# A change to a kernel

A Trainium2 kernel in raw Bass. Each change is traced through the code before it is run; then its result is given, and at the end why.

## The inputs

From the reference program:

~~~python
D_MODEL = 2048
BATCH = 1
SEQ = 256
DEPTH = 1
DEC_BATCH = 8
DEC_SEQ = 4
PAST_LEN = 2048
PAGE_SIZE = 128
N_HEADS = 16
N_KV_HEADS = 4
HEAD_DIM = 64
Q_GROUP = N_HEADS // N_KV_HEADS
ATTN_WIDTH = N_HEADS * HEAD_DIM
KV_WIDTH = N_KV_HEADS * HEAD_DIM
WINDOW = 128
ATTN_BLOCK = 128
ROPE_THETA = 10000.0
POOL_WINDOWS = (2, 4, 8, 16)
N_POOL_GROUPS = 4
POOL_WIDTH = D_MODEL // 2
POOL_GROUP = POOL_WIDTH // N_POOL_GROUPS
POOL_OUT_GROUP = D_MODEL // N_POOL_GROUPS
POOL_HIST = max(POOL_WINDOWS) - 1
IN_WIDTH = ATTN_WIDTH + 2 * KV_WIDTH + POOL_WIDTH + 2 * D_MODEL
PEER_HEADS = 8
N_KEYS = 128
N_EXPERTS = N_KEYS * N_KEYS
D_KEY = 256
HALF_KEY = D_KEY // 2
PEER_TOPK = 16
PEER_CHUNK = 128
ALPHA = (2.0 * DEPTH) ** 0.25
BETA = (8.0 * DEPTH) ** -0.25
LN_EPS = 1e-5
NEG_INF = -1e30
kernel_name = 'hybrid_pool_swa_peer_decode_step'
_drawn_inputs = setup_inputs
def setup_inputs(seed: int = 0) -> dict:
    key = jax.random.key(seed)
    ks = jax.random.split(key, 24)
    f32 = jnp.float32
    buf = min(WINDOW, PAST_LEN)
    nrm = lambda k, shape, scale: jax.random.normal(k, shape, f32) * scale
    return {
        'x_prompt': nrm(ks[0], (BATCH, SEQ, D_MODEL), 1.0),
        'x_sample': nrm(ks[1], (DEC_BATCH, DEC_SEQ, D_MODEL), 1.0),
        'cache_k': nrm(ks[2], (DEC_BATCH, buf, N_KV_HEADS, HEAD_DIM), 1.0),
        'cache_v': nrm(ks[3], (DEC_BATCH, buf, N_KV_HEADS, HEAD_DIM), 1.0),
        'state_pool': nrm(ks[4], (DEC_BATCH, POOL_HIST, POOL_WIDTH), 1.0),
        'w_in': nrm(ks[5], (D_MODEL, IN_WIDTH), D_MODEL ** -0.5),
        'b_in': nrm(ks[6], (IN_WIDTH,), 0.02),
        'attn_sinks': nrm(ks[7], (N_HEADS,), 0.5),
        'w_attn_br': nrm(ks[8], (ATTN_WIDTH, D_MODEL), ATTN_WIDTH ** -0.5),
        'w_pool': nrm(ks[9], (N_POOL_GROUPS, POOL_GROUP, POOL_OUT_GROUP), POOL_GROUP ** -0.5),
        'pool_scale': 1.0 + nrm(ks[10], (N_POOL_GROUPS, POOL_OUT_GROUP), 0.1),
        'w_out': nrm(ks[11], (D_MODEL, D_MODEL), BETA * D_MODEL ** -0.5),
        'ln1_g': 1.0 + nrm(ks[12], (D_MODEL,), 0.02),
        'ln1_b': nrm(ks[13], (D_MODEL,), 0.02),
        'w_query': nrm(ks[14], (D_MODEL, PEER_HEADS * D_KEY), D_MODEL ** -0.5),
        'sub_keys': nrm(ks[15], (PEER_HEADS, 2, N_KEYS, HALF_KEY), HALF_KEY ** -0.5),
        'peer_u': nrm(ks[16], (N_EXPERTS, D_MODEL), D_MODEL ** -0.5),
        'peer_v': nrm(ks[17], (N_EXPERTS, D_MODEL), BETA),
        'ln2_g': 1.0 + nrm(ks[18], (D_MODEL,), 0.02),
        'ln2_b': nrm(ks[19], (D_MODEL,), 0.02),
    }
def setup_inputs(seed=0):
    import zlib
    import numpy as np
    out = dict(_drawn_inputs(seed))
    spreads = {}
    factors = {'b_in': 2.763, 'attn_sinks': 8.0, 'ln2_g': 2.841, 'ln2_b': 2.912}
    for name, (base, spread) in spreads.items():
        noise = np.random.default_rng([zlib.crc32(name.encode()), seed]).standard_normal(out[name].shape)
        drawn = base * np.exp(spread * noise) if base else spread * noise
        out[name] = __import__('jax').numpy.asarray(drawn.astype(out[name].dtype))
    for name, factor in factors.items():
        out[name] = (out[name] * factor).astype(out[name].dtype)
    return out
~~~

## The kernel

This version passes the check below. Parts that the changes do not touch are left out, as marked.

~~~python
from contextlib import ExitStack
import numpy as np
import concourse.bass as bass
from concourse import mybir
F32 = mybir.dt.float32
F32R = mybir.dt.float32r
U32 = mybir.dt.uint32
ALU = mybir.AluOpType
ACT = mybir.ActivationFunctionType
AX_X = mybir.AxisListType.X
P = 128
D = 2048
SEQ = 256
DB, DS = 8, 4
NS = DB * DS
T = SEQ + NS
PAST = 2048
HEADS, KVH, HD = 16, 4, 64
QG = HEADS // KVH
AW, KW = HEADS * HD, KVH * HD
WIN = 128
# ... lines 22 to 24 left out
PH, NK, HK, TOPK = 8, 128, 128, 16
# ... lines 26 to 29 left out
KT = D // P
HU = KT * P // 2
CH = 3
NHALF = 2 * PH
PHASES = {"u": (8, 1), "kv": (4, 1), "q": (8, 1), "gates": (32, 1), "pool": (2, 8), "attn": (8, 2),
          "out": (16, 1), "query": (16, 1), "peer_u": (128, 1), "peer_v": (128, 2)}
UNIT0, OUT0 = {}, {}
_u = _o = 0
for _name, (_n, _k) in PHASES.items():
    UNIT0[_name], OUT0[_name] = _u, _o
    _u += _n
    _o += _n * _k
UNITS = _u
ACT_EV0 = {"u": 0, "kv": 8, "q": 12, "gates": 20, "query": 52, "peer_u": 68}
# ... lines 44 to 50 stand in the diff
TOKS = T // (WITH * 8)
TG = TOKS * 8
CONST = {}
_c = 0
for _name, _n in (("ident", 128), ("cos", T), ("sin", T), ("mask", 2 * WIN), ("smask", WIN + NS),
                  ("ratio", PG * 16), ("iota", 128)):
    CONST[_name] = (_c, _c + _n)
    _c += _n
CONSTS = _c
VEC = {}
# ... lines 61 to 89 left out
class Tally:
    def __init__(self, sem):
        self.sem, self.base, self.k = sem, 0, 0
    def inc(self, instruction):
        instruction.then_inc(self.sem, 1)
        self.k += 1
        return self.base + self.k
    def start(self, i, per):
        self.saved, self.per = self.k, per
        self.base, self.k = self.saved + i * per, 0
    def stop(self, n):
        assert self.k == self.per, (self.k, self.per)
        self.base, self.k = 0, self.saved + n * self.per
def layer(nc, xT, w_in, w_pool, w_attn, w_out, w_query, keysT, peer_u, peer_v, vecs, consts,
# ... lines 104 to 106 left out
    with ctx:
        def sb(name, shape, dt=F32):
            return ctx.enter_context(nc.sbuf_tensor(name, shape, dt))
        def sem(name):
            return ctx.enter_context(nc.semaphore(name))
        a_dram = nc.dram_tensor("gelu_scratch", (2 * BLOCKS, P, 4 * T), F32, kind="Internal").ap()
        g_dram = nc.dram_tensor("gate_scratch", (BLOCKS, P, WITH, 8 * TG), F32, kind="Internal").ap()
        raw = sb("raw", [P, 2, KT * P])
        wh = sb("w_hi", [P, 2, KT * P], F32R)
        wl = sb("w_lo", [P, 2, KT * P], F32R)
        R = sb("R", [P, KT, T])
        bh = sb("b_hi", [P, KT, T], F32R)
        bl = sb("b_lo", [P, KT, T], F32R)
        vec = sb("vec", [P, VECS])
        cst = sb("cst", [P, CONSTS])
        ones = sb("ones", [P, P])
        tiny = sb("tiny", [P, 3])
        with (nc.sbuf_tensor("g_stage", [P, 2, P, TG], F32) as gs,
              nc.sbuf_tensor("gate_T", [P, T], F32) as gT,
              nc.sbuf_tensor("gate_hi", [P, T], F32R) as gh,
              nc.sbuf_tensor("gate_lo", [P, T], F32R) as gl):
# ... lines 128 to 133 stand in the diff
            pass
        F = sb("F", [P, (212863 - 4 * (6 * KT * P + 5 * KT * T + VECS + CONSTS + P)) // 4 - 64])
        def carve(off, *shape):
            n = int(np.prod(shape))
            assert off + n <= F.shape[1], (off, shape, F.shape)
            ap = F[:, off:off + n]
            names = "abcd"[:len(shape)]
            if len(shape) > 1:
                ap = ap.rearrange(f"p ({' '.join(names)}) -> p {' '.join(names)}",
                                  **dict(zip(names, shape)))
            return ap, off + n
        GG, o_front = carve(0, 32, T)
        UP, o = carve(o_front, 8, 16 + SEQ)
        US, o = carve(o, 8, DB, 20)
        PT = []
        for _ in range(2):
# ... lines 150 to 158 left out
        QD = R[:, 12:16, :].rearrange("p a t -> p (a t)")[:, 0:2 * DB * 64].rearrange(
            "p (h b n) -> p h b n", h=2, b=DB)
        RT[1], _ = carve(o_front + 8 * (16 + SEQ) + 8 * DB * 20, 4, T)
        KC, o = carve(o_front, 2, DB, P)
        VC, o = carve(o, DB, KW)
        CS, o2 = carve(o_front + 2 * DB * P + DB * KW, 4, P)
        SM, o2 = carve(o2, 4, 2 * WIN)
        VN, o2 = carve(o2, 2, KW)
        VS, o2 = carve(o2, KW)
        SX, o2 = carve(o2, 4, 8)
        QW, o2 = carve(o2, 2, QG, NS)
        PS, o = carve(o_front, 2, 4, P)
        QS, o = carve(o, 2, T)
        SP_, o = carve(o, 4, 2 * WIN)
# ... lines 173 to 181 stand in the diff
        CV, o = carve(o, CH, PH, TOPK)
        CI, o = carve(o, CH, PH, TOPK)
        LS, o = carve(o, CH, TOPK * TOPK)
        LV, o = carve(o, CH, TOPK)
        LI, o = carve(o, CH, TOPK)
        X1, o = carve(o, CH, PH, TOPK)
        X2, o = carve(o, CH, PH, TOPK)
        GA, o = carve(o, CH, PH, TOPK)
        I1, o = carve(o, CH, PH, TOPK)
        I2, o = carve(o, CH, PH, TOPK)
        CS1, o = carve(o, CH, PH, 1)
        E4, _ = carve(o, PH * TOPK, TOPK)
        AB, o_ab = carve(o_st, 2, 8, T)
# ... lines 195 to 199 left out
        ps = ctx.enter_context(nc.psum_tensor("ps", [P, 8, 512], F32))
        SB4 = ps[:, 2:6, :]
        TB = ps[:, 6, :]
        OB = ps[:, 7, :]
        LNP = (OB[:, 0:T], ps[:, 2, 0:T])
# ... lines 205 to 210 left out
        loaded = [sem(f"half_loaded_{n}") for n in range(4)]
        hi_ready, lo_ready = sem("hi_ready"), sem("lo_ready")
        outs_done = sem("outs_done")
        ev_act, ev_dve = sem("evicted_by_act"), sem("evicted_by_dve")
        x_loaded = [sem(f"x_loaded_{n}") for n in range(4)]
        vec_in = sem("vec_in")
        x_hi, x_lo = sem("x_hi_ready"), sem("x_lo_ready")
        consts_in, caches_in, state_in, keys_in, x_again = (
            sem(n) for n in ("consts_in", "caches_in", "state_in", "keys_in", "x_again"))
        d_split, k_rope, q_rope = sem("pooled_split"), sem("k_rotated"), sem("q_rotated")
        q_side = sem("sample_q_side_by_side")
        dve = sem("dve_order")
        v_turned, v_copied = sem("v_turned"), sem("v_copied")
        sc_cache, sc_copied, sc_turned = sem("s_cache_scores"), sem("s_scores_copied"), sem("s_scores_turned")
        s_sm, s_exp, s_prob = sem("s_shifted"), sem("s_exp"), sem("s_probs")
        s_pt, s_ptc, s_pv, s_oh, s_ol = (sem(n) for n in (
            "s_probs_turned", "s_probs_copied", "s_pv", "s_o_hi", "s_o_lo"))
        h_q, h_scores, h_masked, h_sm, h_exp, h_prob = (sem(n) for n in (
            "h_q_staged", "h_scores", "h_masked", "h_shifted", "h_exp", "h_probs"))
        h_pt, h_ptc, h_pv, h_oh, h_ol = (sem(n) for n in (
            "h_probs_turned", "h_probs_copied", "h_pv", "h_o_hi", "h_o_lo"))
        m_split = sem("merged_split")
        ln_pe, ln_dve, n_aff, n_hi, n_lo = (sem(n) for n in (
            "ln_pe", "ln_dve", "ln_scaled", "h_hi", "h_lo"))
        n_full, y_affine = sem("h_ready"), sem("y_affine_by_dve")
# ... lines 236 to 241 stand in the diff
        oh_ready, g_ev, g_stored = sem("onehots_ready"), sem("gates_evicted"), sem("gates_stored")
        a_stored = [sem("gelu_stored_0"), sem("gelu_stored_1")]
        blk_in = [sem("block_in_0"), sem("block_in_1")]
        act_ready, y_init = sem("gated_ready"), sem("y_init")
        stored, u_stored, kv_stored = sem("outputs_stored"), sem("u_stored"), sem("kv_stored")
        ones_set = sem("ones_set")
        block = ctx.enter_context(nc.Block())
        def bc(ap, axis, n):
            a = ap.unsqueeze(axis)
            shape = list(a.shape)
            shape[axis] = n
            return a.broadcast_to(shape)
        def block_piece(sp, b, s, n, i=None):
            if n < 2:
                dst, src = AB[:, s, 4 * n:4 * n + 4, :].rearrange("p e t -> p (e t)"), \
                    a_dram[bass.ds(2 * b + n, 1)].rearrange("a p n -> p (a n)")
            else:
                w = slice(0, 5) if n == 2 else slice(5, WITH)
                dst, src = GB[:, s, w, :], g_dram[bass.ds(b, 1), :, w, :].rearrange("a p w n -> p (a w) n")
            if n == 0 and i is not None:
                sp.wait_ge(act_ready, 8 * (2 * i + s + 1))
                for m in range(2):
                    sp.wait_ge(a_stored[m], 16 * (2 * i + s + 3) + 1)
            sp.dma_start(dst, src).then_inc(blk_in[s], 16)
        def gate_bank(j, t):
            return ps[:, 2 + 2 * (j % 2) + t // 2, 256 * (t % 2):256 * (t % 2) + 256].rearrange(
# ... lines 268 to 275 left out
        def norm_first(ve, own, link, n, done, take):
# ... lines 277 to 285 left out
            def add(i, mark):
# ... lines 287 to 294 left out
            ve.tensor_tensor(SQ[:, 0], R[:, 0, :], R[:, 1, :], ALU.add).then_inc(ln_dve, 1)
# ... lines 296 to 317 left out
            ve.tensor_tensor(SUMS[:, :, 0], SUMS[:, :, 0], SUMS[:, :, 1], ALU.add).then_inc(ln_dve, 1)
# ... lines 319 to 323 left out
        def norm_last(ve, link, n):
# ... lines 325 to 327 left out
            def centre(e):
                ve.tensor_tensor(R[:, e, :], R[:, e, :], MEAN, ALU.subtract).then_inc(ln_centred, 1)
            def affine(e):
                if n == 0:
                    ve.wait_ge(n_hi, e + 1)
                    g, b, done = V("g1"), V("b1"), n_full
                else:
                    ve.wait_ge(n_aff, KT + e + 1)
# ... lines 336 to 364 left out
        def norm_pool(pool, n):
            pool.wait_ge(ln_mean, n + 1)
            for p in POOL_PAIRS[n]:
                r = R[:, 2 * p:2 * p + 2, :]
                pool.tensor_tensor(r, r, bc(MEAN, 1, 2), ALU.subtract).then_inc(ln_pcentred, 1)
# ... lines 370 to 382 left out
        def values(pe, c, probs):
            for g in range(KVH):
                r = slice(64 * (g % 2), 64 * (g % 2) + 64)
                out = HO[c][r, P * (g // 2):P * (g // 2) + P]
                for kb, pr in enumerate(probs):
                    last = pe.matmul(out, VN[:, kb, g * HD:g * HD + HD], pr[:, g, :],
# ... lines 389 to 391 left out
        def _(sp):
            def load(src, u0, i, j):
                for h in range(2):
                    sp.wait_ge(lo_ready, 2 * (u0 + j) + h - 3 + i * 4)
                    sp.dma_start(raw[:, j % 2, h * HU:h * HU + HU], src[:, h * HU:h * HU + HU])\
                        .then_inc(loaded[2 * (j % 2) + h], 16)
            def stream(src, u0, n, first=0):
                with sp.Fori(0, n // 2) as i:
                    for j in range(2):
                        load(src[first + 2 * i + j], u0, i, j)
            for n in range(4):
                sp.dma_start(R[:, 4 * n:4 * n + 4, :], xT[:, 4 * n:4 * n + 4, :]).then_inc(x_loaded[n], 16)
                if n in (0, 1):
                    for j in range(2):
                        sp.dma_start(raw[:, j, n * HU:n * HU + HU], w_in[j, :, n * HU:n * HU + HU])\
                            .then_inc(loaded[2 * j + n], 16)
            sp.dma_start(vec[:, :], vecs).then_inc(vec_in, 16)
            sp.wait_ge(lo_ready, 3)
            stream(w_in, 2, 2, first=2)
            sp.dma_start(cst[:, :], consts).then_inc(consts_in, 16)
            sp.dma_start(UP[:, :, 0:16], stT[:, 0:8, 0:16]).then_inc(state_in, 16)
            sp.dma_start(US[:, :, :, 0:16], stT[:, :, 16:16 + DB * 16].rearrange("p a (b s) -> p a b s", b=DB))\
                .then_inc(state_in, 16)
            stream(w_in, 4, 20, first=4)
            sp.wait_ge(d_split, PG)
            sp.wait_ge(u_stored, 32)
            sp.wait_ge(q_rope, 1)
            sp.dma_start(KC, kcT).then_inc(caches_in, 16)
            sp.dma_start(VC, vc).then_inc(caches_in, 16)
            stream(w_in, 24, 28, first=24)
            for n in range(2):
                load(w_pool[n], UNIT0["pool"], 0, n)
            stream(w_attn, UNIT0["attn"], 8)
# ... lines 425 to 434 stand in the diff
            for n in range(2):
                sp.wait_ge(a_stored[n], 33)
            for j in range(8):
                load(peer_u[(BLOCKS - 1) * 8 + j], UNIT0["peer_u"] + (BLOCKS - 1) * 8, 0, j)
                block_piece(sp, j // 4, j // 4, j % 4)
            with sp.Fori(0, BLOCKS // 2 - 1) as i:
                for s in range(2):
                    for j in range(8):
                        load(peer_v[16 * i + 8 * s + j], UNIT0["peer_v"] + 8 * s, 8 * i, j)
                        if j < 4:
                            block_piece(sp, 2 * i + s + 2, s, j, i)
            stream(peer_v, UNIT0["peer_v"] + 112, 16, first=112)
            for e in range(0, KT, 2):
                if e < AFFINE[1]:
                    sp.wait_ge(y_normed, e + 2)
                else:
                    sp.wait_ge(y_affine, e + 2 - AFFINE[1])
                sp.dma_start(yT[:, e:e + 2, :], R[:, e:e + 2, :]).then_inc(stored, 16)
            sp.wait_ge(stored, 16 * (3 + KT // 2))
        @block.gpsimd
        def _(pool):
            def lower_half(j, h, mark):
                pool.wait_ge(hi_ready, mark)
                s = slice(h * HU, h * HU + HU)
                pool.tensor_tensor(wl[:, j, s], raw[:, j, s], wh[:, j, s].bitcast(F32),
                                   ALU.subtract).then_inc(lo_ready, 1)
# ... lines 461 to 472 left out
            for e in range(0, KT, 2):
                pool.wait_ge(n_full, e + 2)
                pool.tensor_tensor(bl[:, e:e + 2, :], R[:, e:e + 2, :], bh[:, e:e + 2, :].bitcast(F32),
                                   ALU.subtract).then_inc(n_lo, 1)
# ... lines 477 to 481 left out
        def _(act):
            def hi(phase, i, j):
                units, per = PHASES[phase]
                act.wait_ge(outs_done, OUT0[phase] + (i + j) * per + 1)
                k = (j + 1) % 2
                for h in range(2):
                    act.wait_ge(loaded[2 * k + h], 16 * (UNIT0[phase] // 2 + (j + 1) // 2 + 1) + i * 8)
                    s = slice(h * HU, h * HU + HU)
                    act.activation(wh[:, k, s], raw[:, k, s], ACT.Copy).then_inc(hi_ready, 1)
            def wait_out(phase, n):
                act.wait_ge(outs_done, OUT0[phase] + n + 2)
# ... lines 493 to 500 left out
            for n in range(4):
                act.wait_ge(x_loaded[n], 16)
                act.activation(ah[:, 4 * n:4 * n + 4, :], R[:, 4 * n:4 * n + 4, :], ACT.Copy).then_inc(x_hi, 1)
                if n in (0, 1):
                    for j in range(2):
                        act.wait_ge(loaded[2 * j + n], 16)
                        s = slice(n * HU, n * HU + HU)
                        act.activation(wh[:, j, s], raw[:, j, s], ACT.Copy).then_inc(hi_ready, 1)
            act.wait_ge(vec_in, 16)
            def ev_u(i, j):
# ... lines 511 to 513 left out
                act.activation(US[:, bass.ds(i + j, 1), :, 16:20].rearrange("p a b s -> p (a b) s"),
                               ps[:, j, SEQ:T].rearrange("p (b s) -> p b s", b=DB),
                               ACT.Identity, bias=bias).then_inc(ev_act, 1)
# ... lines 517 to 520 left out
            act.wait_ge(ev_act, 8)
            act.dma_start(uT, UP[:, :, 16 + SEQ - HIST:]).then_inc(u_stored, 16)
            act.dma_start(us, US[:, :, :, 16:20]).then_inc(u_stored, 16)
            act.wait_ge(x_lo, 4)
            def ev_kv(i, j):
                wait_out("kv", i + j)
                act.activation(R[:, bass.ds(8 + i + j, 1), :], ps[:, j:j + 1, 0:T], ACT.Identity,
                               bias=V("b_in")[:, bass.ds(8 + i + j, 1)]).then_inc(ev_act, 1)
            def ev_q(i, j):
                wait_out("q", i + j)
                act.activation(R[:, bass.ds(i + j, 1), :], ps[:, j:j + 1, 0:T], ACT.Identity,
                               bias=V("b_in")[:, bass.ds(12 + i + j, 1)]).then_inc(ev_act, 1)
            def ev_gate(i, j):
                wait_out("gates", i + j)
                act.activation(GG[:, bass.ds(i + j, 1), :], ps[:, j % 2:j % 2 + 1, 0:T], ACT.Sigmoid,
                               bias=V("b_in")[:, bass.ds(20 + i + j, 1)]).then_inc(ev_act, 1)
# ... lines 537 to 541 left out
            for j in range(SAMPLE_UNITS):
                if j == 0:
                    act.wait_ge(v_turned, 1)
                    act.wait_ge(d_split, PG)
                    act.activation(VN, TB.rearrange("p (a b) -> p a b", a=2), ACT.Copy).then_inc(v_copied, 1)
                    act.activation(VS[0:NS, :], OB[0:NS, 0:KW], ACT.Copy).then_inc(v_copied, 1)
# ... lines 548 to 551 left out
                if j == 5:
                    act.wait_ge(s_sm, 2)
                    act.activation(SM[:, :, 0:WIN + NS], SM[:, :, 0:WIN + NS], ACT.Exp).then_inc(s_exp, 1)
                    act.activation(SX[:, 1, 0:4], SX[:, 1, 0:4], ACT.Exp).then_inc(s_exp, 1)
                if j == 6:
                    act.wait_ge(s_pt, 1)
                    act.activation(CS, TB.rearrange("p (a b) -> p a b", a=4), ACT.Copy).then_inc(s_ptc, 1)
                    act.activation(SM[0:NS, 0:2, :].rearrange("p a b -> p (a b)"),
                                   ps[0:NS, 2, :], ACT.Copy).then_inc(s_ptc, 1)
                hi("gates", 0, j)
                if j == 7:
                    act.wait_ge(s_pv, 1)
                    for odd in range(2):
                        act.activation(own_rows(bh, odd), own_cols(odd), ACT.Copy).then_inc(s_oh, 1)
# ... lines 566 to 570 left out
            with act.Fori(0, QG) as m:
                first = SAMPLE_UNITS + HEAD_UNITS * m
                for j in range(HEAD_UNITS):
# ... lines 574 to 580 left out
                    if j in (3, 4, 5):
# ... lines 582 to 584 left out
                        act.activation(dst, TB.rearrange("p (a b) -> p a b", a=4), ACT.Copy).then_inc(h_ptc, 1)
                    hi("gates", first, j)
                    if j == 5:
                        attn_out(m, 0)
                    ev_gate(first, j)
# ... lines 590 to 592 left out
            act.dma_start(st_shift, st_nat[:, DS:, :]).then_inc(stored, 16)
            for j in range(2):
                hi("pool", 0, j)
            units("attn", 8, 0, lambda i, j: None)
            units("out", 16, 0, lambda i, j: None)
            hi("query", 0, 0)
            norm_act(act, 0)
            for e in range(KT):
                act.wait_ge(n_aff, e + 1)
                g, b = V("g1")[:, e:e + 1], V("b1")[:, e:e + 1]
# ... lines 603 to 612 stand in the diff
                if j % 4 == 0:
                    act.wait_ge(a_stored[j // 4], 16 * i + 1)
                act.activation(ST[:, j // 4, j % 4, :], ps[:, j % 2, 0:T], ACT.Gelu).then_inc(ev_act, 1)
            def store_half(i, half):
                act.wait_ge(ev_act, ACT_EV0["peer_u"] + 8 * i + 4 * half + 4)
                act.dma_start(a_dram[2 * i + half], ST[:, half, :, :].rearrange("p e t -> p (e t)"))\
                    .then_inc(a_stored[half], 16)
            def store_gates(w, n):
                if n == 0:
                    act.wait_ge(g_ev, 8 * w + 9)
                    act.wait_ge(g_stored, 64 * w + 65)
                act.dma_start(g_dram[4 * n:4 * n + 4, :, bass.ds(w, 1), :].rearrange("b p w n -> p b (w n)"),
                              gs[:, bass.ds(w % 2, 1), 32 * n:32 * n + 32, :].rearrange(
# ... lines 626 to 635 left out
            act.wait_ge(sc_ev, NHALF + 2)
            with act.Fori(0, BEFORE - 1) as i:
# ... lines 638 to 652 left out
            for e in range(AFFINE[1]):
                act.wait_ge(n_aff, KT + e + 1)
# ... lines 655 to 657 left out
        def _(ve):
            own = Tally(dve)
            def link(instruction):
                ve.wait_ge(dve, own.inc(instruction))
# ... lines 662 to 666 left out
            for n in range(4):
                ve.wait_ge(x_hi, n + 1)
                s = slice(4 * n, 4 * n + 4)
                ve.tensor_tensor(al[:, s, :], R[:, s, :], ah[:, s, :].bitcast(F32), ALU.subtract).then_inc(x_lo, 1)
            ve.wait_ge(ev_act, 8)
# ... lines 672 to 674 left out
            for g in range(PG):
                t = slice(2 * g, 2 * g + 2)
                src = (UP[:, t], US[:, t])
                for level in range(g + 1):
                    step = 1 << level
# ... lines 680 to 689 left out
                for k in range(2):
                    last = ve.scalar_tensor_tensor(
# ... lines 692 to 695 left out
                ve.tensor_tensor(bl[:, t, :], PD, bh[:, t, :].bitcast(F32), ALU.subtract).then_inc(d_split, 1)
                ve.wait_ge(d_split, g + 1)
            def rope(a, b, t0, t1, n, done):
# ... lines 699 to 704 left out
                last = ve.tensor_tensor(b, b, t1, ALU.add)
                last.then_inc(done, 1)
            ve.wait_ge(ev_act, 12)
            rope(K2[:, 0:1], K2[:, 1:2], RT[0][:, 0:1], RT[1][:, 0:1], 1, k_rope)
            ve.wait_ge(ev_act, 20)
# ... lines 710 to 712 left out
            def softmax(buf, n, sink, x, shifted):
                link(ve.tensor_reduce(SX[:, 0, x], buf[:, :, 0:n], AX_X, ALU.max))
                link(ve.tensor_tensor(SX[:, 0, x], SX[:, 0, x], sink, ALU.max))
                ve.tensor_tensor(SX[:, 1, x], sink, SX[:, 0, x], ALU.subtract).then_inc(shifted, 1)
# ... lines 717 to 732 left out
            for half in range(2):
                last = ve.tensor_copy(QW[:, half], qp[:, half, :, SEQ:T])
            last.then_inc(q_side, 1)
            def join_halves(dst, src):
                for g in range(KVH):
                    for half in range(2):
                        to = 64 * (g % 2) + 32 * half
                        last = ve.tensor_copy(dst[to:to + 32, g // 2:g // 2 + 1, :], src(slice(32 * g, 32 * g + 32), half))
# ... lines 741 to 757 left out
            with ve.Fori(0, QG) as m:
# ... lines 759 to 768 left out
                join_halves(QS, lambda r, half: R[r, bass.ds(2 * m + 2 + half, 1), :]).then_inc(h_q, 1)
                for c, n in ((0, WIN), (1, 2 * WIN)):
                    divide(SM if c == 0 else SP_, n, slice(4 * c, 4 * c + 4), h_exp, 4 * m + 2 * c + 2, h_prob)
                for c in range(2):
                    ve.wait_ge(h_oh, 2 * m + c + 1)
                    ve.tensor_tensor(o_tiles(bl, m, c), HO[c].rearrange("p (a b) -> p a b", a=2),
                                     o_tiles(bh, m, c).bitcast(F32), ALU.subtract).then_inc(h_ol, 1)
                own.stop(QG)
            for o in range(16):
                ve.wait_ge(outs_done, OUT0["pool"] + o + 2)
                ve.scalar_tensor_tensor(out=GG[:, o, :], in0=ps[:, o % 2, 0:T], scalar=V("scale")[:, o:o + 1],
                                        in1=GG[:, o, :], op0=ALU.mult, op1=ALU.mult).then_inc(ev_dve, 1)
            ve.wait_ge(ev_dve, 16)
            with ve.Fori(0, 8) as i:
                own.start(i, 2 * 2)
                for j in range(2):
                    o = 2 * i + j
                    ve.wait_ge(outs_done, OUT0["attn"] + o + 2)
                    ve.tensor_tensor(GG[:, bass.ds(16 + o, 1), :], ps[:, j:j + 1, 0:T],
                                     GG[:, bass.ds(16 + o, 1), :], ALU.mult).then_inc(ev_dve, 1)
                    ve.wait_ge(ev_dve, DVE_EV0["attn"] + o + 1)
                    link(ve.tensor_tensor(GG[:, bass.ds(o, 1), :], GG[:, bass.ds(16 + o, 1), :],
                                          GG[:, bass.ds(o, 1), :], ALU.add))
                    link(ve.tensor_copy(ah[:, bass.ds(o, 1), :], GG[:, bass.ds(o, 1), :]))
                    ve.tensor_tensor(al[:, bass.ds(o, 1), :], GG[:, bass.ds(o, 1), :],
                                     ah[:, bass.ds(o, 1), :].bitcast(F32), ALU.subtract).then_inc(m_split, 1)
                own.stop(8)
            ve.wait_ge(x_again, 16)
            def take_out(i, j):
                o = 2 * i + j
                r = R[:, bass.ds(o, 1), :] if not isinstance(i, int) else R[:, o:o + 1, :]
# ... lines 800 to 820 stand in the diff
                ve.tensor_copy(tiny[:, 1:2], tiny[:, 0:1])
            def top16(scores, best, index):
                def stage(make):
                    for c in range(CH):
                        mark = own.inc(make(c))
                    return mark
                hold(stage(lambda c: ve.max(best[c][:, 0:8], scores[c])))
                hold(stage(lambda c: ve.max_index(index[c][:, 0:8], best[c][:, 0:8], scores[c])))
                hold(stage(lambda c: ve.match_replace(scores[c], best[c][:, 0:8], scores[c], -3.0e38)))
                hold(stage(lambda c: ve.max(best[c][:, 8:16], scores[c])))
                ve.wait_ge(dve, stage(lambda c: ve.max_index(index[c][:, 8:16], best[c][:, 8:16], scores[c])))
            with ve.Fori(0, NHALF) as i:
                own.start(i, 1 + 15)
                hold(own.inc(ve.tensor_copy(LS[:, :, 0:P],
                                            SC[:, :, bass.ds(i, 1), :].rearrange("p c a n -> p c (a n)"))))
                top16([LS[:, c, 0:P] for c in range(CH)], [LV[:, c, :] for c in range(CH)],
                      [LI[:, c, :].bitcast(U32) for c in range(CH)])
                ve.tensor_copy(TV[:, :, bass.ds(i, 1), :].rearrange("p c a n -> p c (a n)"), LV)
                ve.tensor_copy(TI[:, :, bass.ds(i, 1), :].rearrange("p c a n -> p c (a n)"),
                               LI.bitcast(U32)).then_inc(r_idx, 1)
                ve.wait_ge(r_idx, i + 1)
                own.stop(NHALF)
            with ve.Fori(0, PH) as h:
                own.start(h, CH + 15)
                for c in range(CH):
                    a = TV[:, c, bass.ds(2 * h, 1), :].rearrange("p a n -> p (a n)")
                    b = TV[:, c, bass.ds(2 * h + 1, 1), :].rearrange("p a n -> p (a n)")
                    mark = own.inc(ve.tensor_tensor(LS[:, c, :].rearrange("p (a b) -> p a b", a=16),
# ... lines 849 to 855 left out
                ve.wait_ge(r_idx, NHALF + h + 1)
# ... lines 857 to 867 left out
            for c in range(CH):
                for half, (x, out) in enumerate(((X1, I1), (X2, I2))):
                    e4 = E4.rearrange("p (h k) j -> p h k j", h=PH)
                    ks = bc(bc(iota16, 1, PH), 2, TOPK)
# ... lines 872 to 880 left out
            for n, dst in enumerate((I1T, I2T, gT[:, :])):
                ve.wait_ge(r_pe, NHALF + n + 1)
# ... lines 883 to 886 left out
            with ve.Fori(0, WITH) as i:
                own.start(i, 8)
                for j in range(8):
                    n = 8 * i + j
                    ve.wait_ge(r_pe, NHALF + 3 + n - 1)
                    for t in range(TOKS):
                        tok = bass.ds(TG * i + TOKS * j + t, 1)
                        ve.tensor_scalar(OH[:, j % 2, 0, t, :], iota, I2T[:, tok], None, ALU.is_equal)
                        for half, g in enumerate((gh, gl)):
                            last = ve.tensor_scalar(OH[:, j % 2, 1 + half, t, :], iota, I1T[:, tok],
                                                    g[:, tok].bitcast(F32), ALU.is_equal, ALU.mult)
                    last.then_inc(oh_ready, 1)
                    ve.wait_ge(r_pe, NHALF + 3 + n + 1)
# ... lines 900 to 903 left out
                    ve.tensor_tensor(gs[:, bass.ds(i % 2, 1), :, TOKS * j:TOKS * j + TOKS].rearrange(
                                         "p a e t -> p t (a e)"), both[:, :, 0, :], GS, ALU.add).then_inc(g_ev, 1)
                own.stop(WITH)
            def gate(s, e):
# ... lines 908 to 911 left out
                ve.tensor_tensor(al[:, 8 * s + e, :], AB[:, s, e, :], ah[:, 8 * s + e, :].bitcast(F32),
                                 ALU.subtract).then_inc(act_ready, 1)
            def take(o, j, i):
                ve.wait_ge(outs_done, OUT0["peer_v"] + i + o + 2)
                ve.tensor_tensor(R[:, j, :], R[:, j, :], ps[:, o % 2, 0:T], ALU.add).then_inc(ev_dve, 1)
# ... lines 917 to 921 left out
            def v_block(i, s):
                ve.wait_ge(blk_in[1 - s], 64 * (i + s + 1))
                ve.wait_ge(outs_done, OUT0["peer_v"] + 32 * i + 16 * s + 1)
# ... lines 925 to 934 left out
            def take_last(i, j):
                o = 2 * i + j
                r = R[:, bass.ds(o, 1), :] if not isinstance(i, int) else R[:, o:o + 1, :]
                ve.wait_ge(outs_done, OUT0["peer_v"] + 16 * (BLOCKS - 1) + o + 2)
                ve.tensor_tensor(r, r, ps[:, j:j + 1, 0:T], ALU.add).then_inc(ev_dve, 1)
# ... lines 940 to 943 left out
        def _(pe):
            def product(bank, slot, tiles, mh, ml, u, m_wait=None):
                out = ps[:, bank, 0:T]
                for n, (t, k) in enumerate(tiles):
                    w = wh[:, slot, t * P:t * P + P]
                    if t % 8 == 0:
                        pe.wait_ge(hi_ready, 2 * u + t // 8 + 1)
                    if m_wait and n % m_wait[1] == 0:
                        pe.wait_ge(m_wait[0], n // m_wait[1] + 1)
                    pe.matmul(out, w, mh(k), start=(n == 0), stop=False)
                    pe.matmul(out, w, ml(k), start=False, stop=False)
                for n, (t, k) in enumerate(tiles):
                    if t % 8 == 0:
                        pe.wait_ge(lo_ready, 2 * u + t // 8 + 1)
                    last = pe.matmul(out, wl[:, slot, t * P:t * P + P], mh(k), start=False,
                                     stop=(n == len(tiles) - 1))
                last.then_inc(outs_done, 1)
            def a_op(t):
                return lambda k: t[:, k, :]
            FULL = [(k, k) for k in range(KT)]
            def unit(phase, evicted, ev0, i, j, mh, ml, m_wait=None):
                pe.wait_ge(evicted, ev0 + i + j - 1)
                product(j % 2, j % 2, FULL, mh, ml, UNIT0[phase] + i + j, m_wait)
            def units(phase, n, first, evicted, ev0, t, step=2):
                with pe.Fori(0, n // step) as i:
                    for j in range(step):
                        unit(phase, evicted, ev0, first + step * i, j, a_op(t[0]), a_op(t[1]))
# ... lines 971 to 1002 stand in the diff
            def gate_unit(first, j):
                unit("gates", ev_act, ACT_EV0["gates"], first, j, a_op(ah), a_op(al))
            pe.wait_ge(ev_act, 12)
            pe.wait_ge(consts_in, 16)
            for c in range(2):
                for v in range(2):
                    pe.transpose(TB[:, (2 * c + v) * P:(2 * c + v + 1) * P], V2[:, v, c * P:c * P + P], ident)
            for v in range(2):
                last = pe.transpose(OB[0:NS, v * P:v * P + P], V2[:, v, SEQ:T], ident)
            last.then_inc(v_turned, 1)
            for j in range(SAMPLE_UNITS):
                if j == 3:
                    pe.wait_ge(q_side, 1)
                    pe.wait_ge(caches_in, 32)
                    for b in range(DB):
                        out = ps[:, 2, :].rearrange("p (n b i) -> p n b i", n=HEADS, b=DB)[:, :, b, :]
                        for half in range(2):
                            last = pe.matmul(out, KC[:, half, b, :], QD[:, half, b, :],
                                             start=(half == 0), stop=(half == 1))
                    last.then_inc(sc_cache, 1)
                if j == 4:
# ... lines 1024 to 1027 left out
                    for half in range(2):
                        for g in range(KVH):
                            r = slice(32 * g, 32 * g + 32)
                            last = pe.matmul(SB4[:, g, 256:256 + NS], QW[r, half].rearrange("p m t -> p (m t)"),
                                             K2[r, half, SEQ:T], start=(half == 0), stop=(half == 1))
                    last.then_inc(sc_turned, 1)
                if j == 6:
# ... lines 1035 to 1037 left out
                    for g in range(KVH):
                        last = pe.transpose(ps[0:NS, 2, g * P:g * P + P], SM[:, g, WIN:WIN + NS], ident)
                    last.then_inc(s_pt, 1)
                if j == 7:
                    pe.wait_ge(s_ptc, 2)
                    pn = SM[0:NS, 0:2, :].rearrange("p a (b c) -> p (a b) c", b=2)
                    for two in range(2):
# ... lines 1045 to 1048 left out
                        for b in range(DB):
                            cols, pc = (a.rearrange("p (n b i) -> p n b i", n=8, b=DB)[:, :, b, :] for a in (
                                out, CS[:, 2 * two:2 * two + 2, :].rearrange("p g n -> p (g n)")))
                            last = pe.matmul(cols, VC[:, b, vs], pc, start=False, stop=(b == DB - 1))
                    last.then_inc(s_pv, 1)
                gate_unit(0, j)
            pe.wait_ge(s_ol, 2)
            with pe.Fori(0, QG) as m:
                first = SAMPLE_UNITS + HEAD_UNITS * m
                for j in range(HEAD_UNITS):
                    if j == 0:
                        pe.wait_ge(h_q, m + 1)
                        pe.wait_ge(h_prob, 2 * m + 1)
                        for c in range(2):
                            for g in range(KVH):
                                r = slice(64 * (g % 2), 64 * (g % 2) + 64)
                                out = SB4[:, g, 0:WIN] if c == 0 else SB4[:, g, WIN:3 * WIN]
                                last = pe.matmul(out, QS[r, g // 2, c * P:c * P + P],
                                                 KK[r, g // 2, 0:WIN * (c + 1)], start=True, stop=True)
                            last.then_inc(h_scores, 1)
                    if j in (3, 4, 5):
# ... lines 1070 to 1074 left out
                        for g in range(KVH):
                            last = pe.transpose(TB[:, g * P:g * P + P], src[:, g, kb * P:kb * P + P], ident)
                        last.then_inc(h_pt, 1)
                    if j == 5:
                        pe.wait_ge(h_ol, 2 * m + 1)
                        pe.wait_ge(h_ptc, 3 * m + 2)
                        last = values(pe, 0, [CS])
                        last.then_inc(h_pv, 1)
                    gate_unit(first, j)
                pe.wait_ge(h_ol, 2 * m + 2)
                pe.wait_ge(h_ptc, 3 * m + 4)
                pe.wait_ge(h_prob, 2 * m + 3)
                last = values(pe, 1, [PS[:, 0], PS[:, 1]])
                last.then_inc(h_pv, 1)
            pe.wait_ge(ev_act, ACT_EV0["gates"] + 32)
            for u in range(2):
                for o in range(8):
# ... lines 1092 to 1095 left out
                    product(n % 2, u, [(2 * o, 2 * g), (2 * o + 1, 2 * g + 1)], a_op(bh), a_op(bl),
                            UNIT0["pool"] + u)
            def pairs(phase, first, i, j, mh, ml):
                for o in range(2):
                    pe.wait_ge(ev_dve, DVE_EV0[phase] + 2 * i + 2 * j + o - 1)
                    product(o, j % 2, [(8 * o + k, k) for k in range(8)], mh, ml, UNIT0[phase] + i + j)
            pe.wait_ge(h_ol, 2 * QG + 1)
            with pe.Fori(0, 4) as i:
                for j in range(2):
                    pairs("attn", 0, 2 * i, j, lambda k: bh[:, 8 + k, :], lambda k: bl[:, 8 + k, :])
            def out_unit(i, j, m_wait=None):
                unit("out", ev_dve, DVE_EV0["out"], i, j, a_op(ah), a_op(al), m_wait=m_wait)
            out_unit(0, 0, m_wait=(m_split, 1))
            out_unit(0, 1)
            for j in range(2):
                out_unit(2, j)
            norm_c(pe, 0)
            with pe.Fori(2, 8) as i:
                for j in range(2):
                    out_unit(2 * i, j)
            norm_sums(pe, 0)
# ... lines 1117 to 1133 stand in the diff
            with pe.Fori(1, 7) as i:
                q_unit(2 * i, 1)
                key_scores(2 * i, 0)
                q_unit(2 * i + 2, 0)
                key_scores(2 * i + 1, 1)
            q_unit(14, 1)
            key_scores(14, 0)
            key_scores(15, 1)
            def u_unit(i, j):
                unit("peer_u", ev_act, ACT_EV0["peer_u"], i, j, a_op(bh), a_op(bl))
            with pe.Fori(0, BEFORE - 1) as i:
                for j in range(8):
                    u_unit(8 * i, j)
            for j in range(8):
                if j == 7:
                    pe.wait_ge(r_idx, NHALF + PH + 1)
                    for src, dst in ((I1, ps[:, 4, :]), (I2, ps[:, 5, :]), (GA, ps[:, 6, :])):
                        for c, n in ((0, P), (1, P), (2, NS)):
                            last = pe.transpose(dst[:, c * P:c * P + n],
                                                src[0:n, c].rearrange("p h k -> p (h k)"), ident[0:n, 0:n])
                        last.then_inc(r_pe, 1)
                u_unit(8 * (BEFORE - 1), j)
            with pe.Fori(0, WITH) as i:
                for j in range(8):
# ... lines 1158 to 1163 left out
                    for t in range(TOKS):
                        last = pe.matmul(gate_bank(j, t), OH[:, j % 2, 0, t, :], OH[:, j % 2, 1:3, t, :],
                                         start=True, stop=True)
                    last.then_inc(r_pe, 1)
# ... lines 1168 to 1171 left out
            pe.wait_ge(ev_act, ACT_EV0["peer_u"] + 128)
# ... lines 1173 to 1216 left out
        np.repeat(attn_sinks.reshape(KVH, QG).T, NS, axis=0),
        ln1_g.reshape(KT, P).T, ln1_b.reshape(KT, P).T, ln2_g.reshape(KT, P).T, ln2_b.reshape(KT, P).T], axis=1)
# ... lines 1219 to 1255 left out
~~~

## The check

Each version is built for the chip and then run in the instruction-level simulator with its race detector on. The run must end, and the outputs must be finite and agree with the reference within bounds. A version can fail by a data race, a semaphore race, a deadlock, NaN or inf, wrong values, a read of memory that it has not written, or a refusal by the build. The simulator fills memory that was never written with NaN and refuses most reads of bytes that still belong to an earlier tile.

## Change 1, to the kernel above

~~~diff
--- before.py
+++ after.py
@@ -44,7 +44,7 @@
 DVE_EV0 = {"pool": 0, "attn": 16, "out": 32, "peer_v": 48}
 SAMPLE_UNITS = 8
 HEAD_UNITS = (32 - SAMPLE_UNITS) // QG
-POOL_PAIRS = (range(1, 5), range(1, 8))
+POOL_PAIRS = (range(1, 4), range(1, 8))
 AFFINE = (0, 12)
 BLOCKS = 16
 BEFORE, WITH = 5, 9
@@ -128,6 +128,13 @@
             pass
         ah = sb("a_hi", [P, KT, T], F32R)
         al = sb("a_lo", [P, KT, T], F32R)
+        with (nc.sbuf_tensor("query_rows", [P, 2, T], F32),
+              nc.sbuf_tensor("query_hi", [P, 2, T], F32R) as QH,
+              nc.sbuf_tensor("query_lo", [P, 2, T], F32R) as QL):
+            pass
+        with (nc.sbuf_tensor("gates_place", [P, 32 * T], F32),
+              nc.sbuf_tensor("keys_hi_lo", [P, NHALF, 2, NK], F32R) as KHL):
+            pass
         head = 2 * 4 * T + 2 * 2 * 8 * T
         with (nc.sbuf_tensor("arena_head", [P, head], F32),
               nc.sbuf_tensor("onehots", [P, 2, 3, TOKS, P], F32R) as OH):
@@ -173,9 +180,10 @@
         SUMS = GG[:, 22:26, :].rearrange("p (k j) t -> p k j t", k=2)
         SQ = GG[:, 26:28, :]
         VAR, RSTD, TMP, MEAN = (GG[:, 28 + n, :] for n in range(4))
+        SK, _ = carve(o_front + 2 * NHALF * NK, NHALF, P)
         ST, o_st = carve(0, 2, 4, T)
-        SK, o = carve(0, NHALF, P)
-        QT, o = carve(o, 2, T)
+        QT, _ = carve(0, 2, T)
+        SL, o = carve(6 * T, CH, P)
         SC, o = carve(o, CH, NHALF, P)
         TV, o = carve(o, CH, NHALF, TOPK)
         TI, o = carve(o, CH, NHALF, TOPK)
@@ -236,6 +244,7 @@
         ln_mean, ln_pcentred = sem("ln_mean"), sem("ln_centred_by_pool")
         ln_centred, ln_var, ln_sqrt, y_normed = (sem(n) for n in (
             "ln_centred", "ln_variance", "ln_sqrt", "y_normed"))
+        keys_split, q_lo = sem("keys_split"), sem("query_lo")
         sc_ev = sem("key_scores_copied")
         r_pe, r_exp_in, r_exp, r_idx, r_turned = (sem(n) for n in (
             "route_pe", "route_shifted", "route_exp", "route_choices", "route_turned"))
@@ -425,10 +434,9 @@
             sp.wait_ge(h_pv, 2 * QG)
             sp.wait_ge(kv_stored, 32)
             sp.dma_start(R[:, :, :], xT).then_inc(x_again, 16)
-            stream(w_out, UNIT0["out"], 8)
-            sp.wait_ge(m_split, KT)
+            sp.wait_ge(h_ol, 2 * QG + 1)
             sp.dma_start(SK, keysT).then_inc(keys_in, 16)
-            stream(w_out, UNIT0["out"] + 8, 8, first=8)
+            stream(w_out, UNIT0["out"], 16)
             stream(w_query, UNIT0["query"], 16)
             stream(peer_u, UNIT0["peer_u"], (BLOCKS - 1) * 8)
             sp.wait_ge(g_stored, 64 * WITH + 65)
@@ -603,10 +611,11 @@
                 act.activation(bh[:, e, :], R[:, e, :], ACT.Identity, scale=g, bias=b).then_inc(n_hi, 1)
             def ev_query(i, j):
                 wait_out("query", i + j)
-                act.activation(QT[:, j, :], ps[:, j, 0:T], ACT.Copy).then_inc(ev_act, 1)
+                act.activation(QT[:, j, :], ps[:, j, 0:T], ACT.Copy)
+                act.activation(QH[:, j, :], ps[:, j, 0:T], ACT.Copy).then_inc(ev_act, 1)
+            ev_query(0, 0)
             hi("query", 0, 1)
-            for j in range(2):
-                ev_query(0, j)
+            ev_query(0, 1)
             units("query", 14, 2, ev_query)
             def ev_peer(i, j):
                 wait_out("peer_u", 8 * i + j)
@@ -800,21 +809,40 @@
                 ve.wait_ge(outs_done, OUT0["out"] + o + 2)
                 ve.scalar_tensor_tensor(out=r, in0=r, scalar=ALPHA, in1=ps[:, j:j + 1, 0:T],
                                         op0=ALU.mult, op1=ALU.add).then_inc(ev_dve, 1)
+            ve.wait_ge(keys_in, 16)
+            link(ve.tensor_copy(KHL[:, :, 0, :], SK))
+            ve.tensor_tensor(KHL[:, :, 1, :], SK, KHL[:, :, 0, :].bitcast(F32), ALU.subtract).then_inc(keys_split, 1)
             ve.wait_ge(m_split, KT)
             norm_first(ve, own, link, 0, DVE_EV0["out"], take_out)
             norm_last(ve, link, 0)
+            def query_low(l, j):
+                ve.wait_ge(ev_act, ACT_EV0["query"] + l + 1)
+                ve.tensor_tensor(QL[:, j, :], QT[:, j, :], QH[:, j, :].bitcast(F32), ALU.subtract).then_inc(q_lo, 1)
+            def key_scores(l, j):
+                ve.wait_ge(sc_ev, l + 2)
+                ve.wait_ge(r_pe, l + 1)
+                b = ps[:, 2 + 2 * j:4 + 2 * j, :].rearrange("p b (c s n) -> p (b c) s n", c=2, s=2)
+                at = bass.ds(l, 1)
+                ve.tensor_copy(SL[:, 0:2], b[:, 0:2, 1])
+                link(ve.tensor_copy(SL[0:NS, 2], b[0:NS, 2, 1]))
+                ve.tensor_tensor(SC[:, 0:2, at, :].rearrange("p c a n -> p c (a n)"), b[:, 0:2, 0], SL[:, 0:2], ALU.add)
+                ve.tensor_tensor(SC[0:NS, 2, at, :].rearrange("p a n -> p (a n)"), b[0:NS, 2, 0], SL[0:NS, 2],
+                                 ALU.add).then_inc(sc_ev, 1)
+            query_low(0, 0)
             ve.wait_ge(n_lo, KT // 2)
             ve.tensor_scalar(R[:, :, :], R[:, :, :], ALPHA, None, ALU.mult).then_inc(y_init, 1)
             ve.sem_inc(sc_ev, 1)
             ve.memset(SC[:, 2], 0.0).then_inc(sc_ev, 1)
             ve.wait_ge(sc_ev, 2)
-            with ve.Fori(0, NHALF // 2) as i:
+            with ve.Fori(0, NHALF // 2 - 1) as i:
+                own.start(i, 2)
                 for j in range(2):
-                    ve.wait_ge(r_pe, 2 * i + j + 1)
-                    ve.tensor_copy(SC[:, 0:2, bass.ds(2 * i + j, 1), :].rearrange("p c a n -> p c (a n)"),
-                                   ps[:, 2 + j, 0:256].rearrange("p (c n) -> p c n", c=2))
-                    ve.tensor_copy(SC[0:NS, 2, bass.ds(2 * i + j, 1), :], ps[0:NS, 2 + j, 256:384].unsqueeze(1))\
-                        .then_inc(sc_ev, 1)
+                    query_low(2 * i + j + 1, 1 - j)
+                    key_scores(2 * i + j, j)
+                own.stop(NHALF // 2 - 1)
+            query_low(NHALF - 1, 1)
+            key_scores(NHALF - 2, 0)
+            key_scores(NHALF - 1, 1)
             ve.wait_ge(sc_ev, NHALF + 2)
             def hold(mark):
                 ve.wait_ge(dve, mark)
@@ -971,32 +999,30 @@
             for s in (h_scores, outs_done):
                 pe.sem_inc(s, 1)
             x = (ah, al)
-            def together(u0, mh, ml, come, tiles, groups):
-                def step(j, k, low):
-                    if k % tiles == 0 and not low:
-                        pe.wait_ge(come, k // tiles + 1)
-                    if k % 8 == 0:
+            def together(u0, mh, ml, come, groups):
+                passes = ((wh, mh), (wh, ml), (wl, mh))
+                def step(j, k, n):
+                    w, m = passes[n]
+                    if n < 2 and k % come[n][1] == 0:
+                        pe.wait_ge(come[n][0], k // come[n][1] + 1)
+                    if n != 1 and k % 8 == 0:
                         mark = 2 * (k // 8) + j if u0 == 0 else 2 * (u0 + j) + k // 8
-                        pe.wait_ge(lo_ready if low else hi_ready, mark + 1)
-                    w = slice(k * P, k * P + P)
-                    if low:
-                        last = pe.matmul(ps[:, j, 0:T], wl[:, j, w], mh[:, k, :], start=False, stop=(k == KT - 1))
-                        if k == KT - 1:
-                            last.then_inc(outs_done, 1)
-                    else:
-                        pe.matmul(ps[:, j, 0:T], wh[:, j, w], mh[:, k, :], start=(k == 0), stop=False)
-                        pe.matmul(ps[:, j, 0:T], wh[:, j, w], ml[:, k, :], start=False, stop=False)
+                        pe.wait_ge(hi_ready if n == 0 else lo_ready, mark + 1)
+                    last = pe.matmul(ps[:, j, 0:T], w[:, j, k * P:k * P + P], m[:, k, :],
+                                     start=(k == 0 and n == 0), stop=(k == KT - 1 and n == 2))
+                    if k == KT - 1 and n == 2:
+                        last.then_inc(outs_done, 1)
                 k0 = 0
                 for group in groups:
                     ks = range(k0, k0 + group)
                     k0 += group
                     if k0 < KT:
-                        order = [(j, k, low) for low in range(2) for k in ks for j in range(2)]
+                        order = [(j, k, n) for n in range(3) for k in ks for j in range(2)]
                     else:
-                        order = [(j, k, low) for j in range(2) for low in range(2) for k in ks]
-                    for j, k, low in order:
-                        step(j, k, low)
-            together(0, ah, al, x_lo, 4, (8, 8))
+                        order = [(j, k, n) for j in range(2) for n in range(3) for k in ks]
+                    for j, k, n in order:
+                        step(j, k, n)
+            together(0, ah, al, ((x_hi, 4), (x_lo, 4)), (8, 8))
             units("u", 6, 2, ev_act, 0, x)
             units("kv", 4, 0, ev_act, ACT_EV0["kv"], x)
             units("q", 8, 0, ev_act, ACT_EV0["q"], x)
@@ -1117,17 +1143,19 @@
             def q_unit(i, j, m_wait=None):
                 unit("query", ev_act, ACT_EV0["query"], i, j, a_op(bh), a_op(bl), m_wait=m_wait)
             def key_scores(l, j):
-                pe.wait_ge(ev_act, ACT_EV0["query"] + l + 1)
+                pe.wait_ge(q_lo, l + 1)
                 pe.wait_ge(sc_ev, l + 1)
-                rhs = SK[:, bass.ds(l, 1), :] if not isinstance(l, int) else SK[:, l:l + 1, :]
+                rhs = KHL[:, bass.ds(l, 1), :, :].rearrange("p l s n -> p (l s) n")
                 for c, n in ((0, P), (1, P), (2, NS)):
-                    last = pe.matmul(ps[0:n, 2 + j:3 + j, c * P:c * P + P], QT[:, j, c * P:c * P + n], rhs,
-                                     start=True, stop=True)
+                    out = ps[0:n, 2 + 2 * j + c // 2, 256 * (c % 2):256 * (c % 2) + 256].rearrange(
+                        "p (s n) -> p s n", s=2)
+                    for k, q in enumerate((QH, QL)):
+                        last = pe.matmul(out, q[:, j, c * P:c * P + n], rhs, start=(k == 0), stop=(k == 1))
                 last.then_inc(r_pe, 1)
             for j in range(2):
                 pe.wait_ge(ev_act, ACT_EV0["query"] + j - 1)
-            together(UNIT0["query"], bh, bl, n_lo, 2, (2, 2, 2, 2, 2, 2, 4))
-            pe.wait_ge(keys_in, 16)
+            together(UNIT0["query"], bh, bl, ((n_hi, 1), (n_lo, 2)), (4, 4, 4, 4))
+            pe.wait_ge(keys_split, 1)
             key_scores(0, 0)
             q_unit(2, 0)
             key_scores(1, 1)
~~~

### Trace

1. The diff in order.
- `POOL_PAIRS[0]` becomes `range(1, 4)`: Pool centres rows 2 to 7 of `R` in the first norm.
- `QH`, `QL` [P,2,T] F32R sit behind a placeholder of 2T words; `KHL` [P,16,2,128] F32R sits behind one of 32T.
- `SK` moves to `o_front + 4096`, `QT` to 0, the new `SL` to 6T; `SC` and all that follows shift.
- New semaphores are `keys_split` and `q_lo`.
- SP loads `SK` after `h_ol`, before `w_out`.
- ACT writes `QT` and `QH`; `ev_query(0,0)` goes ahead of `hi("query",0,1)`.
- DVE splits keys and queries and adds two score halves through `SL`.
- PE's `together` runs three passes; `key_scores` uses banks 2 to 5 and two matmuls per chunk.

2. Arena arithmetic in words, T = 288. `GG` covers 0..9216, so `o_front` = 9216. Both placeholder groups start where `al` ends, which is also where `F` starts. `QT` 0..576, `QH` 576..1152, `QL` 1152..1728. `KHL` 9216..13312. `SK` 13312..15360. The old chain ended near 2624+6144+768+768+384+384+768+48+48+5·384+24+2048 = 15928, inside the same `F`, so `SK` fits. `SL` is 3·128 = 384 words, 1728..2112. `SC` is 6144 words, 2112..8256. `TV` 8256..9024, `TI` 9024..9792.

3. Is the attention area free when SP loads `SK`? Relative to `o_front`, `SK` is 4096..6144 and covers `CS` (4096..4608), `SM` (4608..5632) and `VN` (5632..6144). PE's last reads of them are in `values`, counted by `h_pv`. SP waits `sp.wait_ge(h_pv, 2 * QG)` and then `h_ol` at 9, the value PE also awaits after the heads as "all done". That closes it. `KHL` covers `KC`, `VC`, `PS`, `QS`, `SP_`. DVE writes it after `keys_in`, which follows the same waits.

4. Does the early `h_ol` wait make a cycle? `h_ol` comes from DVE's head loop, and nothing there needs `w_out` units. DVE waits `keys_in` before `norm_first`, and SP issues that load before the `w_out` stream. No cycle.

5. `together` for unit 0: `x_hi` counts 4 increments, waited at k//4+1 = 1..4; `x_lo` likewise. For the query, `n_hi` is awaited at k+1 and `n_lo` at k//2+1 up to 8. `start` holds only for k=0, n=0; `stop` and the increment only for k=15, n=2. Banks 0 and 1 interleave, each as its own accumulation group. In the last group j=0 finishes all passes first, so `outs_done` reaches unit 0's mark before j=1 ends. ACT's `ev_query(0,0)` waits exactly that mark, and `hi("query",0,1)` needs it too. No hang.

6. Query pipeline. `query_low(0,0)` waits `ev_act` 53, which needs PE unit 0, which needs `n_lo` 8. Pool makes that from `n_full`, raised in `norm_last`, earlier on DVE. Closed. The loop runs 7 trips: i=0 splits queries 1, 2 and takes scores 0, 1; i=3 splits 7, 8 and takes 6, 7; i=6 splits 13, 14 and takes 12, 13. The tail does 15, then scores 14 and 15. `own.start(i, 2)` matches one `link` per `key_scores`.

7. Slot reuse. `query_low(l+1)` overwrites the `QL` slot of l−1 after DVE waited `r_pe` for l−1. `ev_query(l)` overwrites the `QH` and `QT` slot of l−2 after unit l, which PE issues after `key_scores(l-2)`, itself behind `q_lo` l−1; TensorE completes matmuls in program order. ACT's unmarked `QT` write precedes its marked `QH` write; the Trainium skill's PSUM page calls the ScalarE queue strict FIFO. Closed.

8. Score banks. PE writes bank 2+2j+c//2 at column 256·(c%2); DVE's view (b c) reads index 0, 1 in the first bank and 2 at the start of the second. Each 256-column group closes before the next `start` in its bank. PE's `sc_ev` wait l+1 gives 1 and 2 for the first two and 3 for l=2, met when score 0 is taken (2+1). DVE's l+2 is its own previous count. Each add has one PSUM operand and one SBUF operand. Only 32 rows of chunk 2 are read, and only those are written. Key halves: `KHL[:, :, 0]` is linked before the subtraction reads it; PE waits `keys_split`.

9. `SC` against its new neighbours. Its memset covers 6208..8256, above old norm rows, and follows the `n_lo` wait. `TI` overlaps `KHL`, but DVE writes it after `sc_ev` 18, hence after the last `r_pe`. Closed.

10. Is `SC` clear of `ST`? `ST` is `carve(0, 2, 4, T)`, so 0..2304. `SC` begins at 2112; before the change it began at 2048+576 = 2624. The shared words are 2112..2304. `ST[:, 1, 3, :]` is 7T..8T = 2016..2304. In `SC` these are all of `SC[:, 0, 0, :]` (2112..2240) and the first 64 words of `SC[:, 0, 1, :]`.

11. Who touches them? ACT writes `ST[:, j // 4, j % 4, :]` in `ev_peer(0,7)`. DVE reads `SC[:, :, bass.ds(i, 1), :]` into `LS` at i=0 and i=1 of the `NHALF` loop. ACT's gate is `act.wait_ge(sc_ev, NHALF + 2)`, which proves only that the scores were written. DVE passes the same value and then starts reading. i=1's read comes after a full `top16` round, with `r_idx` incremented only afterwards.

12. Is the order supplied another way? `ev_peer` waits `outs_done` for peer unit 7 and `a_stored`. PE's loop `with pe.Fori(0, BEFORE - 1)` holds only `u_unit`, waiting on `ev_act`, `hi_ready` and `lo_ready`; its first `r_idx` wait comes at j == 7 of block 4. SP's `peer_u` stream waits on `lo_ready`, and `lower_half` on `hi_ready`. None carries DVE's `SC` reads. The old layout needed none, as among the query and score tiles `ST` met only `SK` and `QT`, both finished at `sc_ev` 18. ACT's loop body after `act.Fori(0, BEFORE - 1)` is left out; a route wait before j=7 of its first trip would close this, but none is printed. The reads likely happen many microseconds earlier, so values would probably come out right, yet nothing printed orders them.

13. Other places. `OH` starts at 11520 and is used after the choices are turned, while `X1` to `I2` are finished. The distribution of rows under the new `POOL_PAIRS` is in left-out lines and is not judged.

14. Weighing. Waits, counts, banks and types of the new score path close. The one open finding is ACT's write of `ST[:, 1, 3, :]` in the first peer block over `SC` halves 0 and 1, which DVE reads for its top 16 with no semaphore between. The forecast is a data race in SBUF, softened by the unseen ACT lines.

Verdict before the run: it fails with a data race (chance of passing: 27 in 100).

### Result

The version failed with a data race.

~~~text
RaceCondition: Single-core race (core 0)
WRITE(F) without proper synchronization with prior op READ(F) which is DVE instruction #480, but this WRITE is only synchronized with DVE instructions through #479.
Prior Instruction I-2999 : DVE TensorCopy out=[dt.float32@F_set+10560:[[16231, 128], [256, 3], [1, 128]]] in=[dt.float32@F_set:R[DVE_tmp_3006][[16231, 128], [2048, 3], [1, 128]]]  update:S[dve_order]++1
Current Instruction I-1731 : ACT Activation wait:S[outs_done]>=R[Activation_tmp_1728] out=[dt.float32@F_set+2016:[[16231, 128], [1, 288]]] in=[dt.float32@ps_set+512:[[4096, 128], [1, 288]], 0, 1, 0] func=ActivationFunctionType.Gelu  update:S[evicted_by_act]++1
~~~

## Trying a fix

Steps 10 and 11 found this: `F_set+2016` is `ST[:, 1, 3, :]`, and DVE #480 copies a half of `SC` into `LS` at `F_set+10560`; ACT's wait reaches #479 only. Starting `SC` at `o_st` removes the overlap without adding a wait.

~~~diff
--- before.py
+++ after.py
@@ -185,5 +185,5 @@
         QT, _ = carve(0, 2, T)
         SL, o = carve(6 * T, CH, P)
-        SC, o = carve(o, CH, NHALF, P)
+        SC, o = carve(o_st, CH, NHALF, P)
         TV, o = carve(o, CH, NHALF, TOPK)
         TI, o = carve(o, CH, NHALF, TOPK)
~~~

`SC` becomes 2304..8448, clear of `ST`; `SL` and the query tiles under `ST` are finished by `sc_ev` 18. Later tiles move 192 words, `TI` to 9216 and the end of `E4` to 15608, inside `F`. The memset now touches old `RSTD` words, as the passing layout did. `TI` and its followers still meet `KHL` only after its last read. The remaining risk is an address in left-out lines. Chance of passing: 88 in 100.

The patched version passed the check.

The run confirms that moving `SC` past `ST` removes the race; a chip run was not made. The patch cures the fault by separating the bytes, adds no wait, and gives up no part of the change and no overlap of work. It costs 192 words further along in `F`, which still fit. No other printed place needs the same mend.

## Why change 1 failed

The overview page of the Trainium skill calls unsynced concurrent access to the same memory a real hazard, so a chip is exposed too. A wait on `sc_ev` orders ACT after the scores were written, and says nothing of DVE's later reads of them. Before the change distance protected these lines: `SC` began at 2624, beyond the end of `ST`. `SL` may stay under `ST`, since its last read precedes the final `sc_ev`.

The trace in hindsight. Steps 10 to 12 decided it. The result settles the doubt over the left-out ACT loop lines: no wait there covers the read. It also settles that the `outs_done` chain gives no such order.

One loose phrase. Step 9 says the memset at 6208..8256 lies "above old norm rows"; if that means higher addresses, it is false. `SUMS` starts at 22·288 = 6336 and `VAR` at 28·288 = 8064, so in the failing version the memset covers `SUMS`, `SQ` and the start of `VAR`, and only its place in the order protects them. `MEAN` (8928..9216) is clear of it.

Step 3 is wrong that PE's last read of `SM` is in `values`: the head loop calls it with `CS` or with `PS`, and its matmul reads those and `VN`. The last `h_pv` still comes after all of PE's transposes in the head loop, so the conclusion of that step stands.

Step 12's "many microseconds earlier" was a guess, and step 13 left the `POOL_PAIRS` rows to unseen lines. The patched version passed, so the check found no second fault behind the race.

To carry over. When a carve offset moves in an arena shared over time, recompute its overlap with every other view of the arena, whatever base each starts at. For each new overlap, check that a chain of waits or an explicit drain puts the new writer after the last access to the old contents, not merely after their production.
